# A change to a kernel

A Trainium2 kernel in Tile. Each change is traced through the code before it is run; then its result is given, and at the end why.

## The inputs

From the reference program:

~~~python
D_MODEL = 1024
BATCH = 1
SEQ = 256
DEPTH = 2
N_EVEN = (DEPTH + 1) // 2
N_ODD = DEPTH // 2
HEAD_DIM = 64
CONV_W = 3
A_W = D_MODEL // 2
B_W = D_MODEL - A_W
POOL_WINDOWS = (2, 4, 8, 16)
N_POOL = len(POOL_WINDOWS)
POOL_G = B_W // N_POOL
EV_IN_W = 3 * A_W + B_W
MIX_W = A_W + B_W
H_FOX = D_MODEL // (2 * HEAD_DIM)
H_MOBA = D_MODEL // (2 * HEAD_DIM)
H_ATT = H_FOX + H_MOBA
ATT_W = H_ATT * HEAD_DIM
OD_IN_W = 3 * ATT_W + H_FOX
ATTN_SCALE = HEAD_DIM ** -0.5
FOX_Q_BLOCK = 128
MOBA_BLOCK = 256
MOBA_TOPK = 3
MOBA_Q_CHUNK = 32
T5_BUCKETS = 32
T5_MAX_DIST = 128
FORGET_BIAS_INIT = 2.0
D_FF = 2816
RMS_EPS = 1e-6
kernel_name = "hybrid_conv_pool_fox_moba_trunk"
_drawn_inputs = setup_inputs
def setup_inputs(seed: int = 0) -> dict:
    key = jax.random.key(seed)
    ks = jax.random.split(key, 17)
    f32 = jnp.float32
    def nrm(k, shape, scale):
        return jax.random.normal(k, shape, f32) * scale
    out_scale = (2 * DEPTH) ** -0.5
    return {
        "x": nrm(ks[0], (BATCH, SEQ, D_MODEL), 1.0),
        "mix_norm_g": 1.0 + nrm(ks[1], (DEPTH, D_MODEL), 0.05),
        "ffn_norm_g": 1.0 + nrm(ks[2], (DEPTH, D_MODEL), 0.05),
        "final_norm_g": 1.0 + nrm(ks[3], (D_MODEL,), 0.05),
        "ev_w_in": nrm(ks[4], (N_EVEN, D_MODEL, EV_IN_W), D_MODEL ** -0.5),
        "ev_conv_w": nrm(ks[5], (N_EVEN, CONV_W, A_W), CONV_W ** -0.5),
        "ev_pool_w": nrm(ks[6], (N_EVEN, N_POOL, POOL_G, POOL_G), POOL_G ** -0.5),
        "ev_pool_scale": 1.0 + nrm(ks[7], (N_EVEN, B_W), 0.1),
        "ev_w_out": nrm(ks[8], (N_EVEN, MIX_W, D_MODEL), MIX_W ** -0.5 * out_scale),
        "od_w_in": nrm(ks[9], (N_ODD, D_MODEL, OD_IN_W), D_MODEL ** -0.5),
        "od_b_f": FORGET_BIAS_INIT + nrm(ks[10], (N_ODD, H_FOX), 0.5),
        "od_w_out": nrm(ks[11], (N_ODD, ATT_W, D_MODEL), ATT_W ** -0.5 * out_scale),
        "rel_bias": nrm(ks[12], (T5_BUCKETS, H_MOBA), 0.5),
        "ffn_w_in": nrm(ks[13], (DEPTH, D_MODEL, 2 * D_FF), D_MODEL ** -0.5),
        "ffn_conv_w": nrm(ks[14], (DEPTH, CONV_W, D_FF), CONV_W ** -0.5),
        "ffn_conv_b": nrm(ks[15], (DEPTH, D_FF), 0.02),
        "ffn_w_out": nrm(ks[16], (DEPTH, D_FF, D_MODEL), D_FF ** -0.5 * out_scale),
    }
def setup_inputs(seed=0):
    import zlib
    import numpy as np
    out = dict(_drawn_inputs(seed))
    spreads = {}
    factors = {'od_b_f': 20.175, 'ffn_conv_b': 7.556}
    for name, (base, spread) in spreads.items():
        noise = np.random.default_rng([zlib.crc32(name.encode()), seed]).standard_normal(out[name].shape)
        drawn = base * np.exp(spread * noise) if base else spread * noise
        out[name] = jnp.asarray(drawn.astype(out[name].dtype))
    for name, factor in factors.items():
        out[name] = (out[name] * factor).astype(out[name].dtype)
    return out
~~~

## The kernel

This version passes the check below.

~~~python
import math
from contextlib import ExitStack
import numpy as np
import concourse.bass as bass
import concourse.tile as tile
from concourse import mybir
from concourse.masks import make_identity
from concourse._compat import with_exitstack
F32 = mybir.dt.float32
F32R = mybir.dt.float32r
AF = mybir.ActivationFunctionType
ALU = mybir.AluOpType
PSUM = bass.MemoryType.PSUM
DRAM = bass.MemoryType.DRAM
P = 128
T = 256
D = 1024
NK = D // P
DFF = 2816
NF = DFF // P
NG = 4
GROUPS = (0, 2, 3, 1)
WINDOWS = (2, 4, 8, 16)
PAD = 16
NH = 8
NPAIR = 8
HD = 64
EPS = 1e-6
BIG = 1e30
LAG = 4
PRIO = 200
ORDERED = {mybir.EngineType.PE}
WARM = 4
BLK = 1024
STAGED = 8
SPLIT = 7
LOOK = 6
LEAD = 8
FIRST = LEAD + T + 512
V_MIX, V_FFN, V_FIN, V_EC, V_PS, V_FC, V_FB = 0, 16, 32, 40, 52, 56, 188
V_N = 232
@with_exitstack
def trunk(ctx, tc, a, out):
    nc = tc.nc
    pool = lambda name, bufs, **k: ctx.enter_context(tc.tile_pool(name=name, bufs=bufs, **k))
    ctx.enter_context(tc.manual_schedule(engines=ORDERED))
    const = pool("const", 1)
    stg = pool("stg", STAGED)
    wgt = pool("wgt", SPLIT)
    hgp = pool("hgp", 1)
    nrm = pool("nrm", 2)
    drp = pool("drp", 1, space=DRAM)
    psA = pool("psA", 4, space=PSUM)
    psB = pool("psB", 4, space=PSUM)
    order = [4, 5, 6, 7, 0, 1, 2, 3]
    ffn_steps = []
    for f in range(NF):
        ffn_steps.append(("in", f))
        if f >= LAG:
            ffn_steps.append(("out", f - LAG))
    ffn_steps += [("out", f) for f in range(NF - LAG, NF - 2)]
    blocks = []
    def block(key, src):
        blocks.append((key, src))
    def even_in_blocks(j):
        for n, kind in enumerate("xy"):
            for q in range(2):
                block(("e" + kind, j, q), a["ev_in"][GROUPS[j], n, :, q * BLK:(q + 1) * BLK])
    def even_out_blocks(j):
        block(("eo", j), a["ev_out"][GROUPS[j]])
        block(("eo", j + NG), a["ev_out"][GROUPS[j] + NG])
    for j in range(1, NG):
        even_in_blocks(j)
        if j >= 2:
            even_out_blocks(j - 2)
    even_out_blocks(NG - 2)
    even_out_blocks(NG - 1)
    def ffn_blocks(l):
        for kind, f in ffn_steps:
            if kind == "in":
                block(("fu", l, f), a["ff_in"][l, f, :, :BLK])
                block(("fg", l, f), a["ff_in"][l, f, :, BLK:])
            else:
                block(("fo", l, f), a["ff_out"][l, f])
        for f in (NF - 2, NF - 1):
            block(("fo", l, f), a["ff_out"][l, f])
    ffn_blocks(0)
    def value_blocks(n):
        for q in range(4):
            block(("v", n, q), a["od_v"][n, :, q * BLK:(q + 1) * BLK])
    def query_key_blocks(p):
        block(("q", p), a["od_qk"][p, :, :BLK])
        block(("k", p), a["od_qk"][p, :, BLK:])
    value_blocks(0)
    query_key_blocks(order[0])
    value_blocks(1)
    for p in order[1:]:
        query_key_blocks(p)
    for p in order:
        block(("oo", p), a["od_out"][p])
    ffn_blocks(1)
    done = {}
    state = {"next": 0, "used": -1}
    def block_tiles(i):
        return (stg.tile([P, BLK], F32, tag="st", name=f"st{i}"),
                wgt.tile([P, BLK], F32R, tag="hi", name=f"hi{i}"),
                wgt.tile([P, BLK], F32R, tag="lo", name=f"lo{i}"))
    def cut(st, hi, lo, s, e):
        nc.scalar.copy(hi[:, s:e], st[:, s:e])
        nc.vector.tensor_sub(lo[:, s:e], st[:, s:e], hi.bitcast(F32)[:, s:e])
    def emit_block(i):
        key, src = blocks[i]
        st, hi, lo = block_tiles(i)
        piece = 512 if i < 2 else BLK
        for s in range(0, BLK, piece):
            nc.sync.dma_start(st[:, s:s + piece], src[:, s:s + piece])
            cut(st, hi, lo, s, s + piece)
        done[key] = (hi, lo)
    def small_block(pool_, src, name):
        cols = src.shape[-1]
        st = pool_.tile([P, cols], F32, name=name + "s")
        hi = pool_.tile([P, cols], F32R, name=name + "h")
        lo = pool_.tile([P, cols], F32R, name=name + "l")
        nc.sync.dma_start(st, src)
        cut(st, hi, lo, 0, cols)
        return hi, lo
    def ahead(n=LOOK):
        while state["next"] < min(state["used"] + 1 + n, len(blocks)):
            emit_block(state["next"])
            state["next"] += 1
    def weights(key):
        state["used"] = max(state["used"], place[key])
        ahead(0)
        return done.pop(key)
    place = {b[0]: i for i, b in enumerate(blocks)}
    dummy = const.tile([P, T], F32, name="dummy")
    nc.vector.memset(dummy, 0.0)
    pw_ = psA.tile([P, 512], F32, tag="ps", name="pwarm")
    for _ in range(WARM):
        nc.tensor.matmul(pw_[:, :T], dummy[:, :P], dummy, start=True, stop=True)
    vec = const.tile([P, V_N], F32, name="vec")
    ident = const.tile([P, P], F32, name="ident")
    make_identity(nc, ident)
    ones = const.tile([P, 1], F32, name="ones")
    nc.vector.memset(ones, 1.0)
    mhalf = const.tile([P, 2], F32, name="mhalf")
    nc.vector.memset(mhalf, -0.5)
    h = const.tile([P, NK, T], F32, name="h")
    def col(i):
        return vec[:, i:i + 1]
    def new_hg():
        t = hgp.tile([P, NK, 2, T], F32R, tag="hg", name="hg")
        return t[:, :, 0, :], t[:, :, 1, :], t
    def scaled_h(hg, b, g0):
        for k in (2 * b, 2 * b + 1):
            scaled_chunk(hg, k, g0)
    def scaled_chunk(hg, k, g0):
        g = col(g0 + k)
        nc.scalar.activation(hg[0][:, k, :], h[:, k, :], AF.Copy, scale=g)
        nc.vector.scalar_tensor_tensor(hg[1][:, k, :], h[:, k, :], g, hg[0].bitcast(F32)[:, k, :],
                                       op0=ALU.mult, op1=ALU.subtract)
    hg = new_hg()
    warm = const.tile([P, 1], F32, name="warm")
    nc.scalar.activation(warm, ones, AF.Square)
    class Stats:
        def __init__(self):
            self.sum = None
        def feed(self, b, h=h):
            sq = nrm.tile([P, 2, T], F32, tag="sq", name="sq")
            nc.scalar.activation(sq, h[:, 2 * b:2 * b + 2, :], AF.Square)
            if self.sum is None:
                self.sum = sq
            else:
                s = nrm.tile([P, 2, T], F32, tag="sqs", name="sqs")
                nc.gpsimd.tensor_add(s, self.sum, sq)
                self.sum = s
        def columns(self, ps):
            tot = nrm.tile([P, T], F32, tag="tot", name="tot", bufs=1)
            nc.gpsimd.tensor_add(tot, self.sum[:, 0, :], self.sum[:, 1, :])
            self.p = ps.tile([P, 512], F32, tag="ps", name="pst")
            for i in range(2):
                nc.tensor.matmul(self.p[:, i:i + 1], tot[:, i * P:(i + 1) * P], ones, start=True, stop=True)
            self.rcol = rstd(self.p)
            return self.rcol
        def rows(self):
            for i in range(2):
                nc.tensor.transpose(self.p[:, 256 + i * P:256 + (i + 1) * P],
                                    self.rcol[:, i:i + 1].to_broadcast([P, P]), ident)
            rrow = nrm.tile([P, T], F32, tag="rrow", name="rrow")
            nc.scalar.copy(rrow, self.p[:, 256:512])
            return rrow
    def rstd(p):
        var = nrm.tile([P, 2], F32, tag="var", name="var")
        nc.vector.tensor_scalar(var, p[:, 0:2], 1.0 / D, EPS, op0=ALU.mult, op1=ALU.add)
        rcol = nrm.tile([P, 2], F32, tag="rcol", name="rcol")
        nc.gpsimd.tensor_tensor(rcol, var, mhalf, op=ALU.pow)
        return rcol
    fs = ExitStack()
    fst = fs.enter_context(tc.tile_pool(name="fst", bufs=1))
    first = fst.tile([P, NK, FIRST], F32, name="first")
    w0h, w0l = ([wgt.tile([P, 2, 512], F32R, tag=t, name=f"{t}{m}_0") for m in range(4)] for t in ("hi", "lo"))
    x0 = first[:, :, LEAD:LEAD + T]
    w0 = first[:, :, LEAD + T:]
    resid = {"t": x0}
    rc = const.tile([P, PAD], F32, name="rc")
    for k in range(NK):
        for s, e in ((0, LEAD + T), (LEAD + T, FIRST)) if k == 0 else ((0, FIRST),):
            nc.sync.dma_start(first[:, k, s:e], a["first"][k, :, s:e])
    st = Stats()
    with tc.manual_schedule(engines={mybir.EngineType.Activation, mybir.EngineType.DVE}):
        for k in range(NK):
            g = first[:, k, 0:1]
            nc.scalar.activation(hg[0][:, k, :], x0[:, k, :], AF.Copy, scale=g)
            wh, wl = (t[k // 2][:, k % 2, :] for t in (w0h, w0l))
            if k == 0:
                nc.vector.tensor_copy(wh, w0[:, k, :])
            else:
                nc.scalar.copy(wh, w0[:, k, :])
            nc.vector.scalar_tensor_tensor(hg[1][:, k, :], x0[:, k, :], g, hg[0].bitcast(F32)[:, k, :],
                                           op0=ALU.mult, op1=ALU.subtract)
            nc.vector.tensor_sub(wl, w0[:, k, :], w0h[k // 2].bitcast(F32)[:, k % 2, :])
        for b in range(4):
            st.feed(b, x0)
    ahead(6)
    nc.sync.dma_start(vec, a["vec"])
    nc.sync.dma_start(rc, a["rcnt"])
    def mm3(o, wh, wl, xh, xl, start, stop, skip=False):
        nc.tensor.matmul(o, wh, xh, start=start, stop=False, skip_group_check=skip)
        nc.tensor.matmul(o, wh, xl, start=False, stop=False, skip_group_check=skip)
        nc.tensor.matmul(o, wl, xh, start=False, stop=stop, skip_group_check=skip)
    def in_chunk(o, w, hg, between=None):
        for k in range(NK):
            if k == NK // 2 and between is not None:
                between()
            s = k * P
            mm3(o, w[0][:, s:s + P], w[1][:, s:s + P], hg[0][:, k, :], hg[1][:, k, :], k == 0, k == NK - 1)
    def in_pair(z, at, hg, between=None):
        for k in range(NK):
            if k == NK // 2 and between is not None:
                between()
            for c in range(2):
                wh, wl = at(k, c)
                mm3(z[:, c, :], wh, wl, hg[0][:, k, :], hg[1][:, k, :], k == 0 and c == 0, k == NK - 1, skip=True)
    def in_halves(z, w, k, x, first=False, last=False):
        wh, wl = (t[:, k * P:(k + 1) * P] for t in w)
        nc.tensor.matmul(z, wh, x[:, k], start=first, stop=False, skip_group_check=True)
        nc.tensor.matmul(z[:, 1, :], wl, x[:, k, 0, :], start=False, stop=last, skip_group_check=True)
    def split(pool_, src, scale, name, bufs=None, between=None):
        kw = {} if bufs is None else {"bufs": bufs}
        hi = pool_.tile([P, T], F32R, tag=name + "h", name=name + "h", **kw)
        lo = pool_.tile([P, T], F32R, tag=name + "l", name=name + "l", **kw)
        if scale is None:
            nc.scalar.copy(hi, src)
        else:
            nc.scalar.activation(hi, src, AF.Copy, scale=scale)
        if between is not None:
            between()
        if scale is None:
            nc.vector.tensor_sub(lo, src, hi.bitcast(F32))
        else:
            nc.vector.scalar_tensor_tensor(lo, src, scale, hi.bitcast(F32), op0=ALU.mult, op1=ALU.subtract)
        return hi, lo
    class Acc:
        def __init__(self, ps):
            self.t = [ps.tile([P, 2, T], F32, tag="ps", name=f"acc{b}") for b in range(4)]
            self.first = [True] * NK
        def add(self, dc, w, y, last):
            o = self.t[dc // 2][:, dc % 2, :]
            s = dc * P
            mm3(o, w[0][:, s:s + P], w[1][:, s:s + P], y[0], y[1],
                self.first[dc] and dc % 2 == 0, last, skip=True)
            self.first[dc] = False
        def add_all(self, w, y):
            for dc in range(NK):
                self.add(dc, w, y, False)
    class TokenAcc:
        def __init__(self, ps):
            self.t = [[ps.tile([P, 512], F32, tag="ps", name=f"ta{i}{n}") for n in range(2)] for i in range(2)]
            for k in range(NK):
                for i in range(2):
                    nc.tensor.matmul(self.t[i][k // 4][:, (k % 4) * P:(k % 4 + 1) * P], h[:, k, i * P:(i + 1) * P],
                                     ident, is_transpose=True, start=k % 4 == 0, stop=False, skip_group_check=True)
        def add(self, i, n, w, y, last):
            s = slice(n * 512, (n + 1) * 512)
            yh, yl = (x[:, i * P:(i + 1) * P] for x in y)
            mm3(self.t[i][n], yh, yl, w[0][:, s], w[1][:, s], False, last, skip=True)
        def add_all(self, w, y):
            for i in range(2):
                for n in range(2):
                    self.add(i, n, w, y, False)
    def close(acc, tail, b, between=None):
        for dc in (2 * b, 2 * b + 1):
            if dc % 2 and between is not None:
                between()
            for i, (w, y) in enumerate(tail):
                acc.add(dc, w, y, i == len(tail) - 1)
        c = slice(2 * b, 2 * b + 2)
        nc.vector.tensor_add(h[:, c, :], acc.t[b], resid["t"][:, c, :])
    def boundary(acc, tail, g0):
        st = Stats()
        hg = new_hg()
        with tc.high_priority(offset=PRIO):
            for b in range(4):
                close(acc, tail, b)
                scaled_h(hg, b, g0)
        for b in range(4):
            st.feed(b)
        ahead()
        return st, hg
    def conv_a(t, u, w0, bias=None):
        if bias is None:
            nc.scalar.activation(t, u, AF.Copy, scale=col(w0 + 2))
        else:
            nc.scalar.activation(t, u, AF.Identity, scale=col(w0 + 2), bias=bias)
    def conv_b(t, u, w0):
        nc.vector.scalar_tensor_tensor(t[:, 1:], u[:, :T - 1], col(w0 + 1), t[:, 1:], op0=ALU.mult, op1=ALU.add)
        nc.vector.scalar_tensor_tensor(t[:, 2:], u[:, :T - 2], col(w0), t[:, 2:], op0=ALU.mult, op1=ALU.add)
    with tc.tile_pool(name="ev", bufs=2) as ev, tc.tile_pool(name="evc", bufs=1) as evc:
        n_lv = sum(i + 2 for i in range(NG))
        lv = evc.tile([P, n_lv, PAD + T], F32, name="lv")
        nc.gpsimd.memset(lv[:, :, 0:PAD], 0.0)
        ya, yb, pooled = {}, {}, {}
        def pool_sums(j, z):
            j = GROUPS[j]
            at = sum(i + 2 for i in range(j))
            nc.vector.tensor_mul(lv[:, at, PAD:], z, rrow)
            for i in range(j + 1):
                s = 1 << i
                nc.gpsimd.tensor_add(lv[:, at + i + 1, PAD:], lv[:, at + i, PAD:], lv[:, at + i, PAD - s:PAD + T - s])
        def pool_less(j):
            j = GROUPS[j]
            at = sum(i + 2 for i in range(j))
            us, cur = lv[:, at, PAD:], at + j + 1
            w = WINDOWS[j]
            pp = ev.tile([P, T], F32, tag="pp", name="pp")
            nc.vector.scalar_tensor_tensor(pp[:, w - 1:], lv[:, cur, PAD + w - 1:], 1.0 / w, us[:, w - 1:],
                                           op0=ALU.mult, op1=ALU.subtract)
            nc.vector.tensor_mul(pp[:, :w - 1], lv[:, cur, PAD:PAD + w - 1], rc[:, :w - 1])
            nc.vector.tensor_sub(pp[:, :w - 1], pp[:, :w - 1], us[:, :w - 1])
            pooled[GROUPS.index(j)] = split(ev, pp, None, "pp_", bufs=3)
        def pool_map(j):
            zp = psA.tile([P, 2, T], F32, tag="ps", name="zp")
            ph = pooled.pop(j)
            g = GROUPS[j]
            mm3(zp[:, 0, :], pwb[0][:, g * P:(g + 1) * P], pwb[1][:, g * P:(g + 1) * P], ph[0], ph[1], True, True)
            yb[j] = split(ev, zp[:, 0, :], col(V_PS + g), "yb", bufs=4)
        def conv_half(j, zx, zy):
            cv = ev.tile([P, T], F32, tag="cv", name="cv")
            nc.vector.tensor_mul(cv, zx[:, 1, :], rrow2)
            nc.vector.tensor_mul(cv, zy[:, 0, :], cv)
            t = ev.tile([P, T], F32, tag="t", name="t")
            conv_a(t, cv, V_EC + 3 * GROUPS[j])
            gb = ev.tile([P, T], F32, tag="gb", name="gb")
            nc.vector.tensor_mul(gb, zy[:, 1, :], rrow)
            conv_b(t, cv, V_EC + 3 * GROUPS[j])
            y = ev.tile([P, T], F32, tag="y", name="y")
            nc.vector.tensor_mul(y, t, gb)
            ya[j] = split(ev, y, None, "ya", bufs=4)
        def even_add(j, between=None):
            acc.add_all(weights(("eo", j)), ya[j])
            if between is not None:
                between()
            acc.add_all(weights(("eo", j + NG)), yb[j])
        rows_box = []
        def even_in(kind, j, between=None):
            z = (psB if j == 1 else psA).tile([P, 2, T], F32, tag="ps", name="z" + kind)
            w = [weights(("e" + kind, j, q)) for q in range(2)]
            def at(k, c):
                b = (k % 4) * 256 + c * P
                return w[k // 4][0][:, b:b + P], w[k // 4][1][:, b:b + P]
            in_pair(z, at, hg, between)
            return z
        zx0, zy0 = (psA.tile([P, 2, T], F32, tag="ps", name="z" + kind) for kind in "xy")
        for k in range(NK):
            products = [(w, x, c) for c in range(4) for w, x in ((w0h, 0), (w0h, 1), (w0l, 0))]
            if k == 0:
                products = [(w, x, c) for w, x in ((w0h, 0), (w0h, 1), (w0l, 0)) for c in range(4)]
            for n, (w, x, c) in enumerate(products):
                nc.tensor.matmul((zx0, zy0)[c // 2][:, c % 2, :], w[k // 2][:, k % 2, c * P:(c + 1) * P], hg[x][:, k, :],
                                 start=k == 0 and w is w0h and x == 0 and c % 2 == 0,
                                 stop=k == NK - 1 and w is w0l, skip_group_check=True)
        pwb = small_block(evc, a["ev_pw"], "pw")
        zx = even_in("x", 1)
        st.columns(psB)
        zy = even_in("y", 1, lambda: rows_box.append(st.rows()))
        rrow = rows_box[0]
        rrow2 = evc.tile([P, T], F32, name="rrow2")
        nc.vector.tensor_mul(rrow2, rrow, rrow)
        pool_sums(0, zx0[:, 0, :])
        conv_half(0, zx0, zy0)
        pool_less(0)
        pool_sums(1, zx[:, 0, :])
        ahead()
        conv_half(1, zx, zy)
        pool_less(1)
        ahead()
        zx = even_in("x", 2)
        pool_sums(2, zx[:, 0, :])
        ahead()
        zy = even_in("y", 2)
        conv_half(2, zx, zy)
        pool_less(2)
        pool_map(0)
        acc = Acc(psB)
        ahead()
        even_add(0, lambda: pool_map(1))
        ahead()
        zx = even_in("x", 3)
        pool_sums(3, zx[:, 0, :])
        pool_map(2)
        ahead()
        zy = even_in("y", 3)
        conv_half(3, zx, zy)
        pool_less(3)
        ahead()
        even_add(1)
        pool_map(3)
        ahead()
        even_add(2)
        ahead()
        tail = [(weights(("eo", NG - 1)), ya[NG - 1]), (weights(("eo", 2 * NG - 1)), yb[NG - 1])]
        st, hg = boundary(acc, tail, V_FFN)
    resid["t"] = h
    fs.close()
    def ffn(l, st, hg, ps_z, ps_acc, kind_acc, end, aside=None):
        with tc.tile_pool(name=f"ff{l}", bufs=2) as fp:
            acc = None
            ready = {}
            rrow = None
            z0 = None
            def new_z():
                return [ps_z.tile([P, 2, T], F32, tag="ps", name=f"z{c}") for c in "ug"]
            def added(z):
                zs = fp.tile([P, 2, T], F32, tag="zs", name="zs", bufs=3)
                zb = fp.tile([P, 2, T], F32, tag="zb", name="zb")
                for c in range(2):
                    nc.scalar.copy(zb[:, c, :], z[c][:, 1, :])
                    nc.vector.tensor_add(zs[:, c, :], z[c][:, 0, :], zb[:, c, :])
                return zs
            def gate(f, zs):
                nc.vector.tensor_mul(zs, zs, rrow[:, None, :].to_broadcast([P, 2, T]))
                t = fp.tile([P, T], F32, tag="t", name="t")
                conv_a(t, zs[:, 0, :], V_FC + (l * NF + f) * 3, bias=col(V_FB + l * NF + f))
                conv_b(t, zs[:, 0, :], V_FC + (l * NF + f) * 3)
                s = fp.tile([P, T], F32, tag="s", name="s")
                nc.scalar.activation(s, t, AF.Silu)
                y = fp.tile([P, T], F32, tag="y", name="y")
                nc.vector.tensor_mul(y, s, zs[:, 1, :])
                ready[f] = split(fp, y, None, "y_", bufs=LAG + 2)
            for kind, f in ffn_steps:
                if kind == "out":
                    if acc is None:
                        acc = kind_acc(ps_acc)
                    acc.add_all(weights(("fo", l, f)), ready.pop(f))
                    ahead()
                    continue
                wu, wg = weights(("fu", l, f)), weights(("fg", l, f))
                z = new_z()
                if f == 0:
                    for k in range(NK):
                        for c in range(2):
                            in_halves(z[c], (wu, wg)[c], k, hg[2], k == 0, k == NK - 1)
                    early = added(z)
                    ahead()
                    continue
                for c in range(2):
                    for k in range(NK):
                        in_halves(z[c], (wu, wg)[c], k, hg[2], k == 0, k == NK - 1)
                    if f == 1 and c == 0:
                        st.columns(ps_acc)
                    if f == 2 and c == 0:
                        rrow = st.rows()
                        for b in range(2):
                            gate(b, (early, zs)[b])
                zs = added(z)
                if f >= 2:
                    gate(f, zs)
                ahead()
                if aside is not None and f == 2:
                    aside(ps_acc)
            tail = [(weights(("fo", l, k)), ready.pop(k)) for k in (NF - 2, NF - 1)]
            return end(acc, tail)
    rowd = drp.tile([NH, P, 384], F32, name="rowd")
    def t5_rows(ps):
        relb = const.tile([32, NH], F32, name="relb")
        nc.gpsimd.dma_start(relb, a["rel_bias"])
        hot = nrm.tile([P, T], F32, tag="tot", name="hot", bufs=1)
        nc.gpsimd.dma_start(hot[:32, :], a["hot"])
        prow = ps.tile([P, 512], F32, tag="ps", name="prow")
        nc.tensor.matmul(prow[:NH, :T], relb, hot[:32, :], start=True, stop=True)
        row = nrm.tile([P, 2, T], F32, tag="sq", name="row")
        row = row.rearrange("p a b -> p (a b)")[:NH, :384]
        nc.gpsimd.memset(row[:, T:], BIG)
        nc.vector.tensor_copy(row[:, :T], prow[:NH, :T])
        nc.gpsimd.dma_start(rowd, row[:, None, :].to_broadcast([NH, P, 384]))
    st, hg = ffn(0, st, hg, psA, psB, Acc, lambda acc, tail: boundary(acc, tail, V_MIX + NK), t5_rows)
    with tc.tile_pool(name="od", bufs=2) as od, tc.tile_pool(name="odc", bufs=1) as odc:
        bf = odc.tile([NH, 1], F32, name="bf")
        nc.gpsimd.dma_start(bf, a["od_b_f"])
        va = [odc.tile([P, D], F32, name=f"va{i}") for i in range(2)]
        def values(n):
            pv = [psA.tile([P, 512], F32, tag="ps", name=f"pv{i}") for i in range(2)]
            for q in range(4):
                w = weights(("v", n, q))
                for kk in range(2):
                    k = q * 2 + kk
                    for i in range(2):
                        xh, xl = (x[:, k, i * P:(i + 1) * P] for x in hg[:2])
                        wh, wl = (x[:, kk * 512:(kk + 1) * 512] for x in w)
                        nc.tensor.matmul(pv[i], xh, wh, start=k == 0, stop=False)
                        nc.tensor.matmul(pv[i], xh, wl, start=False, stop=False)
                        nc.tensor.matmul(pv[i], xl, wh, start=False, stop=k == NK - 1)
                    if n == 0 and k == 6:
                        st.columns(psA)
                ahead()
            for i in range(2):
                nc.scalar.activation(va[i][:, n * 512:(n + 1) * 512], pv[i], AF.Copy, scale=st.rcol[:, i:i + 1])
        values(0)
        wf = small_block(odc, a["od_f"], "wf")
        pf = psA.tile([P, 512], F32, tag="ps", name="pf")
        for k in range(NK):
            mm3(pf[:NH, :T], wf[0][:, k * NH:(k + 1) * NH], wf[1][:, k * NH:(k + 1) * NH],
                hg[0][:, k, :], hg[1][:, k, :], k == 0, k == NK - 1)
        rrow = st.rows()
        rq = odc.tile([P, T], F32, name="rq")
        nc.vector.tensor_scalar(rq, rrow, -(HD ** -0.5), None, op0=ALU.mult)
        xg = odc.tile([NH, T], F32, name="xg")
        nc.vector.tensor_mul(xg, pf[:NH, :T], rrow[:NH, :])
        nc.vector.tensor_scalar(xg, xg, bf, None, op0=ALU.add)
        ab = odc.tile([NH, T], F32, name="ab")
        nc.vector.scalar_tensor_tensor(ab, xg, -1.0, xg, op0=ALU.mult, op1=ALU.max)
        nc.scalar.activation(ab, ab, AF.Exp, scale=-1.0)
        nc.scalar.activation(ab, ab, AF.Ln, bias=1.0)
        fc = odc.tile([NH, 2, P + T], F32, name="fc")
        nc.gpsimd.memset(fc[:, :, :P], 0.0)
        nc.vector.scalar_tensor_tensor(fc[:, 0, P:], xg, 0.0, ab, op0=ALU.min, op1=ALU.subtract)
        cur = 0
        for i in range(8):
            s = 1 << i
            nc.gpsimd.tensor_add(fc[:, 1 - cur, P:], fc[:, cur, P:], fc[:, cur, P - s:P + T - s])
            cur = 1 - cur
        fd = drp.tile([NH, T], F32, name="fd")
        nc.gpsimd.dma_start(fd, fc[:, cur, P:])
        fq = odc.tile([P, 2 * NH], F32, name="fq")
        def f_columns():
            pq = psA.tile([P, 512], F32, tag="ps", name="pq")
            for i in range(2):
                nc.tensor.transpose(pq[:, i * NH:(i + 1) * NH], fc[:, cur, P + i * P:P + (i + 1) * P],
                                    ident[:NH, :NH])
            nc.vector.tensor_copy(fq, pq[:, :2 * NH])
        def pair_bias(p):
            b = od.tile([P, 2, T], F32, tag="bias", name="bias", bufs=3)
            if p < 4:
                s = fd[:, :]
                src = bass.AP(tensor=s.tensor, offset=s.offset + 2 * p * T, ap=[[0, P], [T, 2], [1, T]])
            else:
                s = rowd[:, :, :]
                src = bass.AP(tensor=s.tensor, offset=s.offset + 127 + (2 * p - NH) * P * 384,
                              ap=[[383, P], [P * 384, 2], [1, T]])
            nc.gpsimd.dma_start(b, src)
            return b
        def fox_bias(hh, fbh):
            nb = od.tile([P, 384], F32, tag="nb", name="nb")
            nc.gpsimd.tensor_scalar(nb[:, :T], fbh, fq[:, NH + hh:NH + hh + 1], None, op0=ALU.subtract)
            nc.gpsimd.tensor_scalar(nb[:, T:], fbh[:, :P], fq[:, hh:hh + 1], None, op0=ALU.subtract)
            nc.gpsimd.affine_select(nb[:, P:].rearrange("p (a b) -> p a b", a=2),
                                    nb[:, P:].rearrange("p (a b) -> p a b", a=2),
                                    pattern=[[0, 2], [-1, P]], compare_op=ALU.is_ge, fill=BIG, base=0,
                                    channel_multiplier=1)
            return nb[:, :T], nb[:, T:]
        def bias_of(p):
            b = pair_bias(p)
            if p < 4:
                return [fox_bias(2 * p + s, b[:, s, :]) for s in range(2)]
            return [(b[:, s, :], b[:, s, P:]) for s in range(2)]
        kzs = [odc.tile([P, 2, 2, T], F32R, name=f"kz{i}") for i in range(2)]
        for kz in kzs:
            nc.gpsimd.memset(kz[HD:, :, 0, :].bitcast(F32), 0.0)
            nc.gpsimd.memset(kz[:HD, :, 1, :].bitcast(F32), 0.0)
        def part_keys(kz, kf):
            for s in range(2):
                r = slice(s * HD, (s + 1) * HD)
                nc.scalar.copy(kz[r, 0, s, :], kf[r, :])
                nc.vector.tensor_sub(kz[r, 1, s, :], kf[r, :], kz.bitcast(F32)[r, 0, s, :])
        def scores(qs, kz, bias):
            pr2 = []
            sums = []
            ps1 = psB.tile([P, 2, T], F32, tag="ps", name="ps_s1")
            ps0 = psB.tile([P, 2, T], F32, tag="ps", name="ps_s0")
            for n, (x, y) in enumerate(((0, 0), (0, 1), (1, 0))):
                nc.tensor.matmul(ps1, qs[x][:, P:], kz[:, y], start=n == 0, stop=n == 2)
            for n, (x, y) in enumerate(((0, 0), (0, 1), (1, 0))):
                nc.tensor.matmul(ps0[:, :, :P], qs[x][:, :P], kz[:, y, :, :P], start=n == 0, stop=n == 2)
            for s in range(2):
                n1, n0 = bias[s]
                lg = od.tile([P, 384], F32, tag="lg", name="lg")
                mx = od.tile([P, 2], F32, tag="mx", name="mx")
                nc.vector.tensor_tensor_reduce(lg[:, :T], ps1[:, s, :], n1, 1.0, 3e38, op0=ALU.add, op1=ALU.min,
                                               accum_out=mx[:, 0:1])
                nc.vector.tensor_tensor_reduce(lg[:, T:], ps0[:, s, :P], n0, 1.0, 3e38, op0=ALU.add, op1=ALU.min,
                                               accum_out=mx[:, 1:2])
                sm = od.tile([P, 2], F32, tag="sm", name="sm")
                pr = od.tile([P, 384], F32, tag="pr", name="pr", bufs=4)
                nc.scalar.activation(pr[:, :T], lg[:, :T], AF.Exp, scale=-1.0, bias=mx[:, 0:1], accum_out=sm[:, 0:1])
                nc.scalar.activation(pr[:, T:], lg[:, T:], AF.Exp, scale=-1.0, bias=mx[:, 1:2], accum_out=sm[:, 1:2])
                sums.append(sm)
                pr2.append(pr)
            for sm, pr in zip(sums, pr2):
                rs = od.tile([P, 2], F32, tag="rs", name="rs")
                nc.vector.reciprocal(rs, sm)
                nc.vector.tensor_scalar(pr[:, :T], pr[:, :T], rs[:, 0:1], None, op0=ALU.mult)
                nc.vector.tensor_scalar(pr[:, T:], pr[:, T:], rs[:, 1:2], None, op0=ALU.mult)
            return pr2
        def turn(pr2):
            out2 = []
            for pr in pr2:
                pt = psB.tile([P, 512], F32, tag="ps", name="ps_t")
                nc.tensor.transpose(pt[:, 0:P], pr[:, T:], ident)
                nc.tensor.transpose(pt[:, P:2 * P], pr[:, 0:P], ident)
                nc.tensor.transpose(pt[:, 2 * P:3 * P], pr[:, P:2 * P], ident)
                ptb = od.tile([P, 384], F32, tag="ptb", name="ptb")
                nc.scalar.copy(ptb, pt[:, :384])
                out2.append(ptb)
            return out2
        def mix(p, ptbs):
            po = psB.tile([P, 512], F32, tag="ps", name="po")
            for s, ptb in enumerate(ptbs):
                hh = 2 * p + s
                o = po[s * HD:(s + 1) * HD]
                nc.tensor.matmul(o[:, :T], va[0][:, hh * HD:(hh + 1) * HD], ptb[:, :T], start=True, stop=False)
                nc.tensor.matmul(o[:, P:T], va[1][:, hh * HD:(hh + 1) * HD], ptb[:, T:], start=False, stop=True)
            ready[p] = split(od, po[:, :T], None, "yo", bufs=8)
        ready = {}
        def queries(p, between=None):
            z = psA.tile([P, 512], F32, tag="ps", name="zq")
            in_chunk(z[:, :T], weights(("q", p)), hg, between)
            qf = od.tile([P, T], F32, tag="qf", name="qf")
            nc.vector.tensor_mul(qf, z[:, :T], rq)
            ahead()
            return split(od, qf, None, "qs")
        def keys(p, kz, between=None):
            z = psA.tile([P, 512], F32, tag="ps", name="zk")
            in_chunk(z[:, :T], weights(("k", p)), hg, between)
            kf = od.tile([P, T], F32, tag="kf", name="kf")
            nc.vector.tensor_mul(kf, z[:, :T], rrow)
            part_keys(kz, kf)
            ahead()
        qs, pr, pb, turned = {}, {}, {}, {}
        def score(i):
            pr[i] = scores(qs.pop(i), kzs[i % 2], pb.pop(i))
        def turn_at(i):
            if i >= 0:
                turned[i] = turn(pr.pop(i))
        def mix_at(i):
            if i >= 0:
                mix(order[i], turned.pop(i))
        for i, p in enumerate(order):
            pb[i] = bias_of(p)
            qs[i] = queries(p, lambda: turn_at(i - 2))
            if i >= 1:
                score(i - 1)
            keys(p, kzs[i % 2], lambda: mix_at(i - 2))
            if i == 0:
                values(1)
            if i == 2:
                f_columns()
        acc = Acc(psA)
        def odd_add(i):
            acc.add_all(weights(("oo", order[i])), ready[order[i]])
        odd_add(0)
        turn_at(NPAIR - 2)
        score(NPAIR - 1)
        odd_add(1)
        mix_at(NPAIR - 2)
        odd_add(2)
        turn_at(NPAIR - 1)
        odd_add(3)
        mix_at(NPAIR - 1)
        odd_add(4)
        odd_add(5)
        tail = [(weights(("oo", p)), ready[p]) for p in order[-2:]]
        st, hg = boundary(acc, tail, V_FFN + NK)
    def final(acc, tail):
        with tc.tile_pool(name="fin", bufs=1) as fin:
            gb = fin.tile([P, D], F32, name="gb")
            gsrc = a["gfin"]
            nc.gpsimd.dma_start(gb, bass.AP(tensor=gsrc.tensor, offset=gsrc.offset, ap=[[0, P], [1, D]]))
            sums = fin.tile([P, 2, 2], F32, name="sums")
            junk = fin.tile([P, 512], F32, name="junk")
            hg_ = fin.tile([P, 2, 512], F32, name="hg_")
            o = fin.tile([P, 2, D], F32, name="o")
            var = fin.tile([P, 2], F32, name="var")
            rcol = fin.tile([P, 2], F32, name="rcol")
            for i in range(2):
                r, v = rcol[:, i:i + 1], var[:, i:i + 1]
                for n in range(2):
                    for m, (w, y) in enumerate(tail):
                        acc.add(i, n, w, y, m == len(tail) - 1)
                    nc.scalar.activation(junk, acc.t[i][n], AF.Square, accum_out=sums[:, i, n:n + 1])
                    if n == 0:
                        nc.vector.tensor_mul(hg_[:, i, :], acc.t[i][0], gb[:, :512])
                        nc.vector.tensor_scalar(v, sums[:, i, 0:1], 1.0 / D, EPS, op0=ALU.mult, op1=ALU.add)
                nc.vector.scalar_tensor_tensor(v, sums[:, i, 1:2], 1.0 / D, v, op0=ALU.mult, op1=ALU.add)
                nc.gpsimd.tensor_tensor(r, v, mhalf[:, 0:1], op=ALU.pow)
                nc.vector.scalar_tensor_tensor(o[:, i, 512:], acc.t[i][1], r, gb[:, 512:], op0=ALU.mult, op1=ALU.mult)
                nc.scalar.activation(o[:, i, :512], hg_[:, i, :], AF.Copy, scale=r)
                nc.scalar.dma_start(out[i, :, :512], o[:, i, :512])
                nc.sync.dma_start(out[i, :, 512:], o[:, i, 512:])
    def ordered_final(acc, tail):
        with tc.manual_schedule(engines={mybir.EngineType.Activation, mybir.EngineType.DVE}):
            final(acc, tail)
    ffn(1, st, hg, psB, psA, TokenAcc, ordered_final)
def _t5_bucket():
    dist = np.arange(T)
    exact = 16
    d = np.maximum(dist, 1).astype(np.float32)
    lg = exact + (np.log(d / np.float32(exact)) / np.float32(math.log(128 / exact)) * np.float32(16)).astype(np.int32)
    return np.where(dist < exact, dist, np.minimum(lg, 31))
def _layout(i):
    def chunks(w):
        k, f = w.shape
        return w.reshape(k // P, P, f // P, P).transpose(2, 1, 0, 3).reshape(f // P, P, k)
    def cols(v):
        return v.reshape(-1, P).T
    a = {}
    fcw = i["ffn_conv_w"].reshape(2, 3, NF, P).transpose(3, 0, 2, 1).reshape(P, -1)
    ecw = i["ev_conv_w"][0].reshape(3, NG, P).transpose(2, 1, 0).reshape(P, -1)
    a["vec"] = np.concatenate([cols(i["mix_norm_g"]), cols(i["ffn_norm_g"]), cols(i["final_norm_g"]), ecw,
                               cols(i["ev_pool_scale"][0]), fcw, cols(i["ffn_conv_b"])], axis=1)
    e = chunks(i["ev_w_in"][0])
    e = np.stack([e[12:16], e[4:8], e[8:12], e[0:4]]).reshape(4, NG, P, NK, P)
    f = np.zeros((NK, P, FIRST), np.float32)
    f[:, :, 0] = i["mix_norm_g"][0].reshape(NK, P)
    f[:, :, LEAD:LEAD + T] = i["x"][0].T.reshape(NK, P, T)
    f[:, :, LEAD + T:] = e[:, GROUPS[0]].transpose(2, 1, 0, 3).reshape(NK, P, 4 * P)
    a["first"] = f
    a["ev_in"] = e.reshape(2, 2, NG, P, NK, P).transpose(2, 0, 3, 4, 1, 5).reshape(NG, 2, P, 2 * D)
    a["ev_pw"] = i["ev_pool_w"][0].transpose(1, 0, 2).reshape(P, NG * P)
    a["ev_out"] = i["ev_w_out"][0].reshape(NK, P, D)
    ff = []
    for l in range(2):
        c = chunks(i["ffn_w_in"][l])
        ff.append(np.concatenate([c[:NF], c[NF:]], axis=2))
    a["gfin"] = i["final_norm_g"].reshape(1, D)
    a["ff_in"] = np.stack(ff)
    a["ff_out"] = i["ffn_w_out"].reshape(2, NF, P, D)
    w = i["od_w_in"][0]
    c = chunks(w[:, :2 * D])
    a["od_qk"] = np.concatenate([c[:NK], c[NK:]], axis=2)
    a["od_v"] = w[:, 2 * D:3 * D].reshape(NK, P, 2, 512).transpose(2, 1, 0, 3).reshape(2, P, NK * 512)
    a["od_f"] = w[:, 3 * D:].reshape(NK, P, NH).transpose(1, 0, 2).reshape(P, NK * NH)
    a["od_out"] = i["od_w_out"][0].reshape(NK, P, D)
    a["od_b_f"] = i["od_b_f"].reshape(NH, 1)
    a["rel_bias"] = i["rel_bias"]
    hot = np.zeros((32, T), np.float32)
    hot[_t5_bucket()[::-1], np.arange(T)] = -1.0
    a["hot"] = hot
    a["rcnt"] = np.broadcast_to((1.0 / np.arange(1, PAD + 1)).astype(np.float32), (P, PAD))
    return a
def kernel(**inputs):
    import concourse.bacc as _bacc
    from concourse.bass_utils import run_bass_kernel_spmd as _run
    inputs = {k: np.asarray(v) for k, v in inputs.items()}
    nc = _bacc.Bacc("TRN2", target_bir_lowering=False, num_devices=1)
    arrays, aps = {}, {}
    for name, v in _layout(inputs).items():
        v = np.ascontiguousarray(v)
        arrays[f"in_{name}"] = v
        aps[name] = nc.dram_tensor(f"in_{name}", v.shape, mybir.dt.from_np(v.dtype), kind="ExternalInput").ap()
    out = nc.dram_tensor("out", (2, P, D), F32, kind="ExternalOutput").ap()
    with tile.TileContext(nc) as tc:
        trunk(tc, aps, out)
    r = _run(nc, [arrays], core_ids=[0])
    return np.asarray(r.results[0]["out"]).reshape(1, T, D)
~~~

## The check

Each version is built for the chip and then run in the instruction-level simulator with its race detector on. The run must end, and the outputs must be finite and agree with the reference within bounds. A version can fail by a data race, a semaphore race, a deadlock, NaN or inf, wrong values, a read of memory that it has not written, or a refusal by the build. The simulator fills memory that was never written with NaN and refuses most reads of bytes that still belong to an earlier tile. Tile gives a tile its slot at its first write; tiles of one tag take their slots in the order in which the code first writes them, while other ready work may be reordered; a deadlock over slots is found when the kernel is built. The race detector takes semaphore waits and drains, with what follows from them, as order. Queue order serves between TensorE's matmuls and transposes, except in the row-tile case below; on another engine it does not order a compute instruction's write after an earlier compute instruction's read, whatever the distance. It also counts as data races, when nothing orders them, two engines on one PSUM bank and 32-partition quadrant, reads included; two matmuls from different row tiles of one tiling mode into one bank and quadrant; and two Pool instructions in which different Q7 cores both read or both write the same 16 partitions, the cores being counted from each operand's start partition. A wait on an engine's compute instruction covers its earlier compute instructions. Most reads of SBUF or PSUM bytes last written under another tensor's name are refused, padding included.

## Change 1, to the kernel above

~~~diff
--- before.py
+++ after.py
@@ -245,6 +245,21 @@
         wh, wl = (t[:, k * P:(k + 1) * P] for t in w)
         nc.tensor.matmul(z, wh, x[:, k], start=first, stop=False, skip_group_check=True)
         nc.tensor.matmul(z[:, 1, :], wl, x[:, k, 0, :], start=False, stop=last, skip_group_check=True)
+    ROWS = (slice(0, P // 2), slice(P // 2, P))
+    def in_rows(zs, ws, x, first, last):
+        for k in range(NK):
+            for lo in (0, 1):
+                for z, w, r in zip(zs, ws, ROWS):
+                    wk = w[lo][r, k * P:(k + 1) * P]
+                    if lo:
+                        nc.tensor.matmul(z[:, 1, :], wk, x[r, k, 0, :], start=False, stop=last and k == NK - 1,
+                                         skip_group_check=True)
+                    else:
+                        nc.tensor.matmul(z, wk, x[r, k], start=first and k == 0, stop=False, skip_group_check=True)
+    def mm3_rows(os, ss, ms, start):
+        for n, (i, j) in enumerate(((0, 0), (0, 1), (1, 0))):
+            for o, st_, mv, r, go in zip(os, ss, ms, ROWS, start):
+                nc.tensor.matmul(o, st_[i][r], mv[j][r], start=go and n == 0, stop=False, skip_group_check=True)
     def split(pool_, src, scale, name, bufs=None, between=None):
         kw = {} if bufs is None else {"bufs": bufs}
         hi = pool_.tile([P, T], F32R, tag=name + "h", name=name + "h", **kw)
@@ -273,6 +288,15 @@
         def add_all(self, w, y):
             for dc in range(NK):
                 self.add(dc, w, y, False)
+        UNITS = 8
+        def add_rows(self, w, y, units):
+            for u in units:
+                dcs = [u // 4 + 2 * ((u + v) % 4) for v in (0, 2)]
+                mm3_rows([self.t[dc // 2][:, dc % 2, :] for dc in dcs],
+                         [[x[:, dc * P:(dc + 1) * P] for x in w] for dc in dcs], (y, y),
+                         [self.first[dc] and dc % 2 == 0 for dc in dcs])
+                for dc in dcs:
+                    self.first[dc] = False
     class TokenAcc:
         def __init__(self, ps):
             self.t = [[ps.tile([P, 512], F32, tag="ps", name=f"ta{i}{n}") for n in range(2)] for i in range(2)]
@@ -284,10 +308,12 @@
             s = slice(n * 512, (n + 1) * 512)
             yh, yl = (x[:, i * P:(i + 1) * P] for x in y)
             mm3(self.t[i][n], yh, yl, w[0][:, s], w[1][:, s], False, last, skip=True)
-        def add_all(self, w, y):
-            for i in range(2):
-                for n in range(2):
-                    self.add(i, n, w, y, False)
+        UNITS = 4
+        def add_rows(self, w, y, units):
+            at = [divmod((u + v) % 4, 2) for u in units for v in (0, 2)]
+            for pair in zip(at[::2], at[1::2]):
+                mm3_rows([self.t[i][n] for i, n in pair], [[x[:, i * P:(i + 1) * P] for x in y] for i, n in pair],
+                         [[x[:, n * 512:(n + 1) * 512] for x in w] for i, n in pair], (False, False))
     def close(acc, tail, b, between=None):
         for dc in (2 * b, 2 * b + 1):
             if dc % 2 and between is not None:
@@ -447,15 +473,30 @@
                 y = fp.tile([P, T], F32, tag="y", name="y")
                 nc.vector.tensor_mul(y, s, zs[:, 1, :])
                 ready[f] = split(fp, y, None, "y_", bufs=LAG + 2)
+            def out_step(f, between=None):
+                nonlocal acc
+                if acc is None:
+                    acc = kind_acc(ps_acc)
+                w, y, n = weights(("fo", l, f)), ready.pop(f), acc.UNITS
+                acc.add_rows(w, y, range(n // 2))
+                if between is not None:
+                    between()
+                acc.add_rows(w, y, range(n // 2, n))
+                ahead()
             for kind, f in ffn_steps:
                 if kind == "out":
-                    if acc is None:
-                        acc = kind_acc(ps_acc)
-                    acc.add_all(weights(("fo", l, f)), ready.pop(f))
-                    ahead()
+                    if f >= NF - LAG:
+                        out_step(f)
                     continue
                 wu, wg = weights(("fu", l, f)), weights(("fg", l, f))
                 z = new_z()
+                if f >= LAG:
+                    in_rows(z, (wu, wg), hg[2], True, False)
+                    def rest():
+                        in_rows(z[::-1], (wg, wu), hg[2], False, True)
+                        gate(f, added(z))
+                    out_step(f - LAG, rest)
+                    continue
                 if f == 0:
                     for k in range(NK):
                         for c in range(2):
~~~

### Trace

1. Hunks in order.
- Hunk 1 adds `ROWS` (partitions 0:64 and 64:128), `in_rows` and `mm3_rows`: matmuls with K=64 on two row tiles, alternating between two PSUM tiles.
- Hunk 2 adds `Acc.add_rows` with `UNITS = 8`, writing `acc0..acc3`, each [128, 2, 256] fp32, one bank.
- Hunk 3 replaces `TokenAcc.add_all` with `add_rows`, `UNITS = 4`, writing the four `ta` banks.
- Hunk 4 adds `out_step`. For f >= 4 the "in" step becomes `in_rows`, half of out(f-4), swapped `in_rows` with `gate`, then the other half. It touches tags "ps", "hi", "lo", "st", "y_h", "y_l", and through `added` and `gate` also "zs", "zb", "t", "s", "y". No new SBUF tile appears.

2. Loop coverage. `ffn_steps` holds in 0..3, then (in 4, out 0) up to (in 21, out 17), then out 18 and out 19. Listed "out" steps run only for f >= 18, so outs 18 and 19 run there. Outs 0..17 run through `out_step(f - LAG, rest)`. Outs 20 and 21 are the tail. Each out runs once. `ready.pop(0)` at f=4 finds the entry made by `gate(0, early)` at f=2. `rrow` is set at f=2, before any `rest`.

3. Values of `in_rows`. First call: `z[0]` gets wu rows 0:64, and `z[1]` gets wg rows 64:128. Second call, with `z[::-1], (wg, wu)`: `z[1]` gets wg rows 0:64, and `z[0]` gets wu rows 64:128. Both contractions are complete. `start=first and k == 0` sits on the lo=0 matmul, which writes the whole [128, 2, 256] bank, once per bank. The out matmuls in between go to `ps_acc` banks, and a start clears only its own bank. `stop` falls on k=7, lo=1 of the second call. The sums match `in_halves`.

4. Values of `Acc.add_rows`. The pairs (rows 0:64, rows 64:128) are: u=0 (0,4), u=1 (2,6), u=2 (4,0), u=3 (6,2), u=4 (1,5), u=5 (3,7), u=6 (5,1), u=7 (7,3). Each dc gets both halves. On out 0, start is set for dc 0 and 4 at u=0 and for dc 2 and 6 at u=1, once per bank. u=2 and u=3 accumulate. Odd dc find columns 256:512 clear and overwrite, then accumulate at u=6 and u=7. The tail's `add` sees `first` false. The products (0,0), (0,1), (1,0) are wh·yh, wh·yl, wl·yh, as in `mm3`.

5. Values of `TokenAcc.add_rows`. The pairs are u=0 ((0,0),(1,0)), u=1 ((0,1),(1,1)), u=2 ((1,0),(0,0)), u=3 ((1,1),(0,1)). Each bank gets both halves with `(False, False)` starts, on top of the transposed `h`. The stationary operand is y, the moving operand is w, as in `add`.

6. Operand legality. Both operands are sliced with the same `r`, starting at partition 0 or 64, which are legal tile positions. Outputs start at partition 0 with 128 columns, and N is 512 or 256, within a bank. The Trainium skill does not say whether float32r operands are accepted in a row-tiled matmul, so a refusal can be neither shown nor excluded.

7. Weight slots. `SPLIT` is 7 and `LOOK` is 6. In layer-local order the blocks for f=4 are fu4, fg4, fo0, fu5, fg5, fo1, fu6, fg6, fo2. `ahead()` at the end of `out_step(0)` emits up to fo2, six past fo0. fo2 has a slot once the blocks up to fg4 are released, and the last reader of fu4 and fg4, the second `in_rows`, stands before that `ahead()`. The blocks between are read later, but none of their slots is wanted yet. During the step fu4, fg4 and fo0 are being read, and fu5, fg5 and fo1, emitted before, can hold slots too, six of seven. The previous `ahead()` after in 3 reaches six past fg3, which is fo1, and the blocks up to fu3 are already read. No cycle forms over "hi" and "lo".

8. PSUM and y slots. `ps_z` has four slots and two z tiles per step. z(f+1) takes the free pair, while z(f) is released by `added(z)`. `kind_acc(ps_acc)` is still made after `in_rows` of f=4, behind `st.p` and `prow`, whose last readers were issued at f=2. "y_" has six slots. `gate(f)` now writes y(f) while y(f-4) is still being read, which is five live tiles. This fits.

9. Row tiles on one bank. The Trainium skill, page "PSUM — Partial Sum Buffer", states that different row tiles cannot access the same bank at once and that software has to synchronise them. The check likewise says queue order does not serve across row tiles. Within one unit the two row tiles write different banks. The question is what separates the two row tiles that write the same bank at different times.

10. Layer 0, f=4, TensorE order:
- `in_rows` first call, 32 matmuls: z0 from rows 0:64, z1 from rows 64:128.
- `add_rows(range(0,4))`. u=0 writes acc0 (dc 0) from rows 0:64 and acc2 (dc 4) from rows 64:128, six matmuls. u=1 writes acc1 and acc3, six matmuls. u=2 writes acc2 from rows 0:64 and acc0 from rows 64:128.
So acc2, all four quadrants, columns 0:256, is written by row tile 64 at u=0 and by row tile 0 at u=2. Both use the 64-row mode. Six matmuls lie between them.

11. Does anything order u=0 before u=2? Order needs a wait at or before the u=2 matmul, on something that follows from completion of the u=0 matmul. u=2 reads `w[i][0:64, 512:640]` and `y[j][0:64]`. Their producers are `cut` of fo0 and `split` of y0. These were issued before u=0 and depend on nothing u=0 does. A wait at u=1 for the slots of acc1 and acc3 concerns readers of earlier tiles (`st.p`, `prow`, tiles of the even layer), all older than u=0. `between()` comes only after u=3. The added lines hold no drain, no barrier and no manual dependency. Tile gives two TensorE instructions on one tile queue order only, and `ORDERED = {mybir.EngineType.PE}` fixes that same order. The six matmuls of distance are not an order under the check. The pair is unordered.

12. The same pattern recurs. acc0 has the mirrored pair at u=0 and u=2, and acc1 and acc3 at u=1 and u=3. z0 is written from rows 0:64 in the first `in_rows` and from rows 64:128 in `rest`, 24 out matmuls later. The waits between them are on y(f-4), fo and acc slots, whose producers precede the first call's completion. In layer 1, `range(0,2)` and `range(2,4)` are split by `rest`, but `added(z)` waits on TensorE rather than the reverse, and outs 18 and 19 have no `between` at all.

13. Weighing. Arithmetic, start flags, slot counts and written bytes close in steps 2 to 8. A refusal over float32r row tiles is possible but rests on no printed line. The unordered writes of step 11 occur on every schedule, first at layer 0, out 0, unit 2 against unit 0. The forecast is that the build succeeds and the detector reports a data race between two row tiles on an `Acc` bank.

Verdict before the run: it fails with a data race (chance of passing: 13 in 100).

### Result

The version failed with a data race.

~~~text
PsumBankConflict: PSUM bank conflict (core 0): PE WRITE(acc2_1452) and the earlier PE WRITE(acc2_1452) both use PSUM bank 6, partitions 0-31, and nothing orders them: the earlier instruction is PE instruction #767 and engine PE is only synchronized with PE instructions through #697. PSUM collision: two Tensor Engine matmuls from different row tiles (stationary operands at SBUF partitions 64 and 0, tiling mode 64x128) write the same PSUM bank quadrant (partitions 0-127 and 0-127) without ordering. The PE array runs different row tiles of one tiling mode concurrently; on trn2 this is NRT error 1004 (PSUM_COLLISION) at 4 or more fp32 columns per matmul and silently wrong sums at 1-2 columns.
Prior Instruction I-1459 :  PE Matmult out=[dt.float32@acc2_1452_set:[[512, 128], [1, 256]]] in=[dt.float32r@y_h_1277_set+16384:[[256, 64], [1, 256]], dt.float32r@lo30_1331_set+66048:[[1024, 64], [1, 128]]] start_tensor_calc=False stop_tensor_calc=False tile_size=(64, 128) tile_position=(64, 0) 
Current Instruction I-1466 :  PE Matmult out=[dt.float32@acc2_1452_set:[[512, 128], [1, 256]]] in=[dt.float32r@y_h_1277_set:[[256, 64], [1, 256]], dt.float32r@hi30_1330_set+512:[[1024, 64], [1, 128]]] start_tensor_calc=False stop_tensor_calc=False tile_size=(64, 128) tile_position=(0, 0) 
~~~

## Trying a fix

Step 11 found it: I-1459, PE #767, is unit 0's last row-64 write to acc2; I-1466 is unit 2's row-0 write, PE synchronized only through #697. Acc row swaps need a wait following completion; step 12's z pair can instead get one bank per row tile.

~~~diff
--- before.py
+++ after.py
@@ -247,18 +247,16 @@
         nc.tensor.matmul(z[:, 1, :], wl, x[:, k, 0, :], start=False, stop=last, skip_group_check=True)
     ROWS = (slice(0, P // 2), slice(P // 2, P))
-    def in_rows(zs, ws, x, first, last):
+    def in_rows(zs, ws, x):
         for k in range(NK):
-            for lo in (0, 1):
-                for z, w, r in zip(zs, ws, ROWS):
-                    wk = w[lo][r, k * P:(k + 1) * P]
-                    if lo:
-                        nc.tensor.matmul(z[:, 1, :], wk, x[r, k, 0, :], start=False, stop=last and k == NK - 1,
+            for c, w in enumerate(ws):
+                for n, (i, j) in enumerate(((0, 0), (0, 1), (1, 0))):
+                    for z, r in zip(zs, ROWS):
+                        nc.tensor.matmul(z[:, c, :], w[i][r, k * P:(k + 1) * P], x[r, k, j, :],
+                                         start=k == 0 and c == 0 and n == 0, stop=k == NK - 1 and n == 2,
                                          skip_group_check=True)
-                    else:
-                        nc.tensor.matmul(z, wk, x[r, k], start=first and k == 0, stop=False, skip_group_check=True)
     def mm3_rows(os, ss, ms, start):
         for n, (i, j) in enumerate(((0, 0), (0, 1), (1, 0))):
             for o, st_, mv, r, go in zip(os, ss, ms, ROWS, start):
-                nc.tensor.matmul(o, st_[i][r], mv[j][r], start=go and n == 0, stop=False, skip_group_check=True)
+                nc.tensor.matmul(o, st_[i][r], mv[j][r], start=go and n == 0, stop=n == 2, skip_group_check=True)
     def split(pool_, src, scale, name, bufs=None, between=None):
         kw = {} if bufs is None else {"bufs": bufs}
@@ -289,8 +287,9 @@
             for dc in range(NK):
                 self.add(dc, w, y, False)
-        UNITS = 8
-        def add_rows(self, w, y, units):
-            for u in units:
-                dcs = [u // 4 + 2 * ((u + v) % 4) for v in (0, 2)]
+        def add_rows(self, w, y, turn):
+            order_ = [(0, 4), (2, 6), (1, 5), (3, 7)]
+            if turn:
+                order_ = [(q, p) for p, q in order_[::-1]]
+            for dcs in order_:
                 mm3_rows([self.t[dc // 2][:, dc % 2, :] for dc in dcs],
                          [[x[:, dc * P:(dc + 1) * P] for x in w] for dc in dcs], (y, y),
@@ -298,4 +297,5 @@
                 for dc in dcs:
                     self.first[dc] = False
+            return self.t[dcs[1] // 2][:, dcs[1] % 2, :]
     class TokenAcc:
         def __init__(self, ps):
@@ -309,10 +309,12 @@
             yh, yl = (x[:, i * P:(i + 1) * P] for x in y)
             mm3(self.t[i][n], yh, yl, w[0][:, s], w[1][:, s], False, last, skip=True)
-        UNITS = 4
-        def add_rows(self, w, y, units):
-            at = [divmod((u + v) % 4, 2) for u in units for v in (0, 2)]
-            for pair in zip(at[::2], at[1::2]):
+        def add_rows(self, w, y, turn):
+            order_ = [((0, 0), (1, 0)), ((0, 1), (1, 1))]
+            if turn:
+                order_ = [(q, p) for p, q in order_[::-1]]
+            for pair in order_:
                 mm3_rows([self.t[i][n] for i, n in pair], [[x[:, i * P:(i + 1) * P] for x in y] for i, n in pair],
                          [[x[:, n * 512:(n + 1) * 512] for x in w] for i, n in pair], (False, False))
+            return self.t[pair[1][0]][pair[1][1]]
     def close(acc, tail, b, between=None):
         for dc in (2 * b, 2 * b + 1):
@@ -457,10 +459,11 @@
             def new_z():
                 return [ps_z.tile([P, 2, T], F32, tag="ps", name=f"z{c}") for c in "ug"]
-            def added(z):
+            def added(z, by_row=False):
                 zs = fp.tile([P, 2, T], F32, tag="zs", name="zs", bufs=3)
                 zb = fp.tile([P, 2, T], F32, tag="zb", name="zb")
                 for c in range(2):
-                    nc.scalar.copy(zb[:, c, :], z[c][:, 1, :])
-                    nc.vector.tensor_add(zs[:, c, :], z[c][:, 0, :], zb[:, c, :])
+                    za, zc = (z[0][:, c, :], z[1][:, c, :]) if by_row else (z[c][:, 0, :], z[c][:, 1, :])
+                    nc.scalar.copy(zb[:, c, :], zc)
+                    nc.vector.tensor_add(zs[:, c, :], za, zb[:, c, :])
                 return zs
             def gate(f, zs):
@@ -478,9 +481,10 @@
                 if acc is None:
                     acc = kind_acc(ps_acc)
-                w, y, n = weights(("fo", l, f)), ready.pop(f), acc.UNITS
-                acc.add_rows(w, y, range(n // 2))
+                w, y = weights(("fo", l, f)), ready.pop(f)
+                o = acc.add_rows(w, y, f % 2)
+                nc.scalar.copy(warm, o[:, 0:1])
                 if between is not None:
                     between()
-                acc.add_rows(w, y, range(n // 2, n))
+                acc.add_rows(w, y, 1 - f % 2)
                 ahead()
             for kind, f in ffn_steps:
@@ -492,8 +496,7 @@
                 z = new_z()
                 if f >= LAG:
-                    in_rows(z, (wu, wg), hg[2], True, False)
                     def rest():
-                        in_rows(z[::-1], (wg, wu), hg[2], False, True)
-                        gate(f, added(z))
+                        in_rows(z, (wu, wg), hg[2])
+                        gate(f, added(z, True))
                     out_step(f - LAG, rest)
                     continue
~~~

Each half keeps one row tile per accumulator bank. ScalarE reads the half's last output, and the opposite half begins by writing that output, so its wait covers every earlier matmul. Neighbouring outs meet in the same assignment. Each z bank has one row tile, and added sums the two. No tile is added. The remaining risks are a refusal of the mid-accumulation read or of accumulation after stop, and float32r tiling; they weigh less than the closed order. Chance of passing: 80 in 100.

The patched version passed the check.

The run confirms that the build and the detector accept the patched version, and the values agree; it was not run on a chip. The patch cures the fault: a real wait now stands at each swap of row tiles. It gives up the 512-column products and the two-part form of `in_rows`. `TokenAcc` and the z banks were mended too, but no run tested those hunks alone.

## Why change 1 failed

The rule comes from the check and from the Trainium skill, "PSUM — Partial Sum Buffer": different row tiles may not write one bank at once, and software must order them. Before the change `add_all` and `in_halves` used the full array, where queue order serves.

On a chip an overlap gives status 1004; whether six matmuls of distance prevent it is not settled (not run).

The trace in hindsight. Steps 10 and 11 decided it. The doubt of step 6 is settled for the build, which accepted float32r operands with `tile_size=(64, 128)`. Step 11's list of earlier slot owners was a guess at slot assignment; the message supports its conclusion that no wait reached unit 0. The further pairs of step 12 were not reached in the failing run; the patched version removes or orders them, and no run tested them alone.

To carry over. When matmuls from different row tiles of one tiling mode write the same PSUM bank and 32-partition quadrant, accumulating or not, list for each bank and quadrant the row tile of every write in issue order. At each switch of row tile, look for a wait that follows from completion of the earlier matmul, or an explicit drain, since queue order and distance do not count.
